# A change to a kernel

A Trainium2 kernel in Tile. Each change is traced through the code before it is run; then its result is given, and at the end why.

## The inputs

From the reference program:

~~~python
D_MODEL = 1024
BATCH = 1
SEQ = 512
DEPTH = 2
GRID_W = 64
CTX_LEN = 256
HEAD_DIM = 64
ROPE_BASE = 10000.0
EPS = 1e-6
NEG_INF = -1e30
Q_BLOCK = 128
NA_HEADS = 8
NA_WIN_R = 8
NA_WIN_C = 16
NA_QCB = 16
NA_KCB = 32
NA_WIDTH = NA_HEADS * HEAD_DIM
NA_SCALE = HEAD_DIM ** -0.5
MLA_HEADS = 8
MLA_Q_LORA = 384
MLA_KV_LORA = 256
MLA_NOPE = 64
MLA_ROPE = 32
MLA_V = 64
MLA_QK = MLA_NOPE + MLA_ROPE
MLA_WIDTH = MLA_HEADS * MLA_V
MLA_SCALE = MLA_QK ** -0.5
DIFF_HEADS = 4
DIFF_D = 64
DIFF_V = 2 * DIFF_D
DIFF_QK_WIDTH = DIFF_HEADS * 2 * DIFF_D
DIFF_WIDTH = DIFF_HEADS * DIFF_V
DIFF_SCALE = DIFF_D ** -0.5
N_BRANCH = 3
BRANCH_WIDTH = 512
IN_SPLITS = (NA_WIDTH, NA_WIDTH, NA_WIDTH,
             MLA_Q_LORA, MLA_KV_LORA, MLA_ROPE,
             DIFF_QK_WIDTH, DIFF_QK_WIDTH, DIFF_WIDTH,
             N_BRANCH * BRANCH_WIDTH, N_BRANCH * D_MODEL)
D_IN = sum(IN_SPLITS)
kernel_name = "hybrid_natten_mla_diffattn_prefix_dit"
~~~

The reference program's inputs, by name, type and shape:

~~~text
x: float32 [1, 512, 1024]
c: float32 [1, 1024]
ctx: float32 [1, 256, 1024]
c_ctx: float32 [1024]
norm_g: float32 [2, 1024]
w_ada: float32 [2, 1024, 3072]
b_ada: float32 [2, 3072]
w_in: float32 [2, 1024, 8352]
na_rpb: float32 [2, 8, 15, 31]
na_q_g: float32 [2, 64]
na_k_g: float32 [2, 64]
mla_cq_g: float32 [2, 384]
mla_ckv_g: float32 [2, 256]
w_uq: float32 [2, 384, 768]
w_ukv: float32 [2, 256, 1024]
mla_q_g: float32 [2, 96]
mla_k_g: float32 [2, 96]
diff_q_g: float32 [2, 64]
diff_k_g: float32 [2, 64]
diff_lq1: float32 [2, 64]
diff_lk1: float32 [2, 64]
diff_lq2: float32 [2, 64]
diff_lk2: float32 [2, 64]
diff_subln_g: float32 [2, 128]
w_br: float32 [2, 3, 512, 1024]
w_out: float32 [2, 1024, 1024]
~~~

## The kernel

This version passes the check below. Parts that the changes do not touch are left out, as marked.

~~~python
import math
from contextlib import ExitStack
import concourse.bass as bass
import concourse.tile as tile
from concourse import mybir
F32 = mybir.dt.float32
F32R = mybir.dt.float32r
AF = mybir.ActivationFunctionType
ALU = mybir.AluOpType
AX = mybir.AxisListType
P = 128
D = 1024
KT = 8
SEQ = 512
CTX = 256
NTOK = CTX + SEQ
NT = NTOK // P
DEPTH = 2
EPS = 1e-6
NA_SCALE = 64 ** -0.5
MLA_SCALE = 96 ** -0.5
DIFF_SCALE = 64 ** -0.5
NEG = -1e30
# ... lines 24 to 30 stand in the diff
C_N = 258
S_COSD, S_SIND, S_COSM, S_SINM = 0, 256, 512, 640
# ... lines 33 to 40 stand in the diff
    def __init__(self, ctx, tc, io):
        self.tc, self.nc, self.io = tc, tc.nc, io
        nc = self.nc
        self.cpool = ctx.enter_context(tc.tile_pool(name="cpool", bufs=1))
        self.lpool = ctx.enter_context(tc.tile_pool(name="lpool", bufs=2))
        self.wpool = ctx.enter_context(tc.tile_pool(name="wpool", bufs=1))
        self.ps = ctx.enter_context(tc.tile_pool(name="ps", bufs=1, space=bass.MemoryType.PSUM))
        self.dram = ctx.enter_context(tc.tile_pool(name="dram", bufs=1, space=bass.MemoryType.DRAM))
        self.nsplit = 0
        self.rowsd = {}
        self.uid = 0
        c = self.cst = self.cpool.tile([P, C_N], F32, name="cst")
        nc.sync.dma_start(c, io["cst"])
        self.ident = c[:, C_ID:C_ID + P]
        self.ones = c[:, C_ONE:C_ONE + P]
        self.nhalf = self.cpool.tile([P, 16], F32, name="nhalf")
        nc.gpsimd.memset(self.nhalf, -0.5)
        self.x1 = self.dram.tile([SEQ, D], F32, name="x1")
    def n(self, s):
        self.uid += 1
        return f"{s}_{self.uid}"
    def sc(self):
        return self.ps.tile([P, 1024], F32, tag="sc", bufs=self.NSC, name=self.n("sc"))
    def bk(self):
        return self.ps.tile([P, 512], F32, tag="bk", bufs=self.NBK, name=self.n("bk"))
    NSC, NBK, NPJ, NFL = 1, 2, 3, 1
    def fl(self):
        return self.ps.tile([P, 512], F32, tag="fl", bufs=self.NFL, name=self.n("fl"))
    def pj(self):
        return self.ps.tile([P, 512], F32, tag="pj", bufs=self.NPJ, name=self.n("pj"))
    def mm3(self, out, a, b, first, last):
        mm = self.nc.tensor.matmul
        mm(out, a[0], b[0], start=first, stop=False)
        mm(out, a[0], b[1], start=False, stop=False)
        mm(out, a[1], b[0], start=False, stop=last)
    def split(self, hi, lo, src, he="a", le=None):
        nc = self.nc
        if he == "a":
            nc.scalar.copy(hi, src)
        elif he == "v":
            nc.vector.tensor_copy(hi, src)
        else:
            nc.gpsimd.tensor_scalar(hi, src, 1.0, 0.0, ALU.mult, ALU.add)
        (nc.gpsimd if le == "g" else nc.vector).tensor_tensor(lo, src, f(hi), ALU.subtract)
    def gsplit(self, hi, lo, src, g):
        self.nc.scalar.activation(hi, src, AF.Copy, scale=g)
        self.nc.vector.scalar_tensor_tensor(lo, src, g, f(hi), ALU.mult, ALU.subtract)
    def unit(self, src, shape, gain=None, pool=None):
        nc = self.nc
        a, b = shape
        m = a * b
        st = self.wpool.tile([P, 768], F32, tag="ws", bufs=2, name=self.n("ws"))
        nc.sync.dma_start(st[:, :m], src.rearrange("p a b -> p (a b)"))
        w = self.wpool.tile([P, 2, 768], F32R, tag="w", bufs=5, name=self.n("w"))
        if gain is not None:
            for i in range(a):
                sl = slice(i * b, (i + 1) * b)
                nc.scalar.activation(w[:, 0, sl], st[:, sl], AF.Copy, scale=gain[:, i:i + 1])
                nc.vector.scalar_tensor_tensor(w[:, 1, sl], st[:, sl], gain[:, i:i + 1], f(w[:, 0, sl]), ALU.mult, ALU.subtract)
        else:
            self.nsplit += 1
            self.split(w[:, 0, :m], w[:, 1, :m], st[:, :m], "a", "g" if self.nsplit % 3 == 0 else "v")
        return [w[:, j, :m].rearrange("p (a b) -> p a b", a=a) for j in range(2)]
    def units(self, src, kstep, gain=None):
        _, k, nn = src.shape
        out = []
        for k0 in range(0, k, kstep):
            u = self.unit(src[:, k0:k0 + kstep, :], (kstep, nn), None if gain is None else gain[:, k0:k0 + kstep])
            out += [(u[0][:, i, :], u[1][:, i, :]) for i in range(kstep)]
        return out
    def rstd(self, out, ss, inv, cols):
        nc = self.nc
        nc.vector.tensor_scalar(out, ss, inv, EPS, ALU.mult, ALU.add)
        nc.gpsimd.tensor_tensor(out, out, self.nhalf[:, :cols], ALU.pow)
    def setup(self):
        nc, io = self.nc, self.io
        cc = self.cpool.tile([P, KT, 2], F32, name="cc")
        nc.sync.dma_start(cc, io["cc"])
# ... lines 119 to 128 stand in the diff
        pp = self.cpool.tile([P, PP_N], F32, name=f"pp{l}")
        nc.sync.dma_start(pp, io["pp"][l])
        g = self.cpool.tile([P, 4], F32, name=f"gg{l}")
        nc.vector.scalar_tensor_tensor(g[:, 0:1], pp[:, PP_NAQ:PP_NAQ + 1], NA_SCALE, pp[:, PP_NAK:PP_NAK + 1], ALU.mult, ALU.mult)
        nc.vector.memset(g[:, 1:2], 1.0)
# ... lines 134 to 140 stand in the diff
        r = self.lpool.tile([P, R_N], F32, tag="rows", bufs=1, name=f"rows{l}")
        nc.sync.dma_start(r, io["rp"][l])
        nc.vector.tensor_scalar(r[:, R_MK:R_MK + 32], r[:, R_MK:R_MK + 32], MLA_SCALE, None, ALU.mult)
        nc.vector.tensor_scalar(r[:, R_DK:R_DK + 64], r[:, R_DK:R_DK + 64], DIFF_SCALE, None, ALU.mult)
        lv = r[:, R_L:R_L + 256].rearrange("p (a b c) -> p a b c", a=2, b=2)
        pr = pool.tile([P, 2, 64], F32, tag="lamp", bufs=1, name=f"lamp{l}")
        nc.vector.tensor_tensor(pr, lv[:, :, 0, :], lv[:, :, 1, :], ALU.mult)
        e = self.lpool.tile([P, 2], F32, tag="lame", bufs=1, name=f"lame{l}")
        nc.vector.tensor_reduce(e, pr, AX.X, ALU.add)
        nc.scalar.activation(e, e, AF.Exp)
        nl = self.cpool.tile([P, 1], F32, name=f"nlam{l}")
        nc.vector.scalar_tensor_tensor(nl, e[:, 1:2], -Lp["lam_init"], e[:, 0:1], ALU.add, ALU.subtract)
        Lp["nlam"] = nl
        Lp["rows"] = r
    def ada_rows(self, l, ch, rows, pool, fast):
        nc, io = self.nc, self.io
        ps = self.bk() if fast else self.fl()
        w = io["w_ada"][l, ch]
# ... lines 159 to 214 stand in the diff
        nc, io = self.nc, self.io
        HL = DEPTH * 8
        E = self.dram.tile([HL, 8, 63, 8], F32, name="rpbE")
        self.biasd = self.dram.tile([HL, 3, P, 256], F32, name="rpbB")
# ... lines 219 to 231 left out
    def norm_tile(self, pool, xt):
        nc = self.nc
        junk = pool.tile([P, D], F32, tag="junk", bufs=1, name=self.n("junk"))
        ss = self.lpool.tile([P, 1], F32, tag="ssx", bufs=6, name=self.n("ssx"))
        nc.scalar.activation(junk, xt, AF.Square, accum_out=ss)
        self.rstd(ss, ss, 1.0 / D, 1)
        nc.vector.tensor_scalar(xt, xt, ss, None, ALU.mult)
    def hT_alloc(self, l):
        self.hctx = self.tc.tile_pool(name=f"hpool{l}", bufs=1, side="right")
        hpool = self.hctx.__enter__()
        self.h = [hpool.tile([P, KT, NTOK], F32R, tag=f"h{j}", name=f"h{l}_{j}") for j in range(2)]
    def make_h(self, l, pool, xn, s, ks=range(KT)):
        nc = self.nc
        A, B = self.L[l]["A"], self.L[l]["B"]
# ... lines 246 to 248 left out
        for k in ks:
            ps = self.bk() if k % 2 else self.pj()
            for t in range(ntl):
                nc.tensor.transpose(ps[:, t * P:(t + 1) * P], xn[t][:, k * P:(k + 1) * P], self.ident)
            tmp = pool.tile([P, 512], F32, tag="htmp", bufs=3, name=self.n("htmp"))[:, :w]
            hi, lo = (self.h[j][:, k, c0:c0 + w] for j in range(2))
            a, b = A[:, k, s:s + 1], B[:, k, s:s + 1]
            if k % 2:
                nc.vector.tensor_scalar(tmp, ps[:, :w], a, b, ALU.mult, ALU.add)
                self.split(hi, lo, tmp, "a", "g")
            else:
                nc.scalar.activation(tmp, ps[:, :w], AF.Identity, scale=a, bias=b)
                nc.gpsimd.tensor_scalar(hi, tmp, 1.0, 0.0, ALU.mult, ALU.add)
                nc.vector.tensor_tensor(lo, tmp, f(hi), ALU.subtract)
    def proj_tok(self, ps, ws, t):
        for k in range(KT):
            a = [self.h[j][:, k, t * P:(t + 1) * P] for j in range(2)]
            self.mm3(ps, a, ws[k], k == 0, k == KT - 1)
    def zgate(self, l, zi, sub, pool):
        nc, io = self.nc, self.io
        ws = self.units(io["w_z"][l, zi], 4)
        zs = pool.tile([P, NTOK], F32, tag="zs", bufs=2, name=self.n("zs"))
        for c0, w in self.cols(l):
            ps = self.fl()
            for k in range(KT):
                self.mm3(ps[:, :w], ws[k], [self.h[j][:, k, c0:c0 + w] for j in range(2)], k == 0, k == KT - 1)
            nc.scalar.activation(zs[:, c0:c0 + w], ps[:, :w], AF.Tanh, scale=0.5)
            nc.vector.scalar_tensor_tensor(zs[:, c0:c0 + w], zs[:, c0:c0 + w], 1.0, ps[:, :w], ALU.add, ALU.mult)
        return zs
    def cols(self, l):
        return ((0, 384), (384, 384)) if l == 0 else ((256, 512),)
    def proj_nd(self, l, kind, pr, pool, br):
        nc, io, Lp = self.nc, self.io, self.L[l]
        ws = self.units(io["w_qkv"][l, (0 if kind == "N" else 4) + pr], 2)
        qk = [pool.tile([P, 2, NTOK], F32R, tag="qk", name=self.n("qk")) for _ in range(2)]
        V = [pool.tile([P, 3, 256], F32R, tag="V", name=self.n("V")) for _ in range(2)]
        for tp in range(3):
            qks = []
            for t in (2 * tp, 2 * tp + 1):
                kv = l == 1 and t < 2
                o = P if kv else 0
# ... lines 290 to 306 stand in the diff
                    if t < 2:
                        nc.vector.tensor_tensor(q3, q3, br["G"][:, 2 - na:2].unsqueeze(2).to_broadcast([P, na, 2, 64]), ALU.mult)
                    else:
                        C, S = br["C"][:, t - 2], br["S"][:, t - 2]
                        t2 = pool.tile([P, 2, 2, 64], F32, tag="t2", name=self.n("t2"))
                        for x, y in ((0, 32), (32, 0)):
                            nc.gpsimd.tensor_tensor(t2[:, :, :, x:x + 32], q3[:, :, :, y:y + 32], S[:, :, x:x + 32].unsqueeze(2).to_broadcast([P, 2, 2, 32]), ALU.mult)
                        nc.vector.tensor_tensor(q3, q3, C.unsqueeze(2).to_broadcast([P, 2, 2, 64]), ALU.mult)
                        nc.vector.tensor_tensor(q3, q3, t2, ALU.add)
                qks.append(qn)
            kv = l == 1 and tp == 0
            pt = self.pj()
            for i, qn in enumerate(qks):
                for j in ((1,) if kv else (0, 1)):
                    nc.tensor.transpose(pt[:, j * 256 + i * P:j * 256 + (i + 1) * P], qn[:, j * P:(j + 1) * P], self.ident)
            c = slice(tp * 256, tp * 256 + 256)
            p3 = pt.rearrange("p (a t) -> p a t", a=2)
            if kind == "N":
                if not kv:
                    self.split(qk[0][:, 0, c], qk[1][:, 0, c], p3[:, 0])
                self.gsplit(qk[0][:, 1, c], qk[1][:, 1, c], p3[:, 1], Lp["g"][:, 0:1])
            else:
                o = 1 if kv else 0
                self.split(qk[0][:, o:, c], qk[1][:, o:, c], p3[:, o:])
        out = dict(V=V)
        out["q"] = lambda m, j, c0, w: qk[j][64 * m:64 * m + 64, 0, c0:c0 + w]
        out["k"] = lambda m, j, c0, w: qk[j][64 * m:64 * m + 64, 1, c0:c0 + w]
        if kind == "N":
            Vs = br["pool"].tile([P, 3, 256], F32R, tag="Vs", name=self.n("Vs"))
            nc.sync.dma_start(f(Vs[0:64, 0, :]), f(V[0][64:128, 2, :]))
            nc.sync.dma_start(f(Vs[0:64, 1:3, :]), f(V[1][64:128, 0:2, :]))
            nc.sync.dma_start(f(Vs[64:128, :, :]), f(V[1][0:64, :, :]))
            out["Vs"] = Vs
            out["bias"] = []
            for ty in range(3):
# ... lines 342 to 345 left out
                nc.gpsimd.tensor_tensor(bt[:, 0:2], bt[:, 0:2], bt[:, 2:3].to_broadcast([P, 2, 256]), ALU.add)
                out["bias"].append(bt)
        return out
    def vwrite(self, kind, vt, src):
        nc = self.nc
        if kind == "D":
            hi, lo, s = vt[:, 0:128], vt[:, 128:256], src
        else:
            v = vt.rearrange("p (a b) -> p a b", b=64)
            hi, lo = v[:, ::3, :], v[:, 1:3, :]
            s = src if len(src.shape) == 3 else src.rearrange("p (a b) -> p a b", b=64)
        nc.scalar.copy(hi, s)
        nc.vector.tensor_tensor(lo, s, f(hi), ALU.subtract)
    def mla_prep(self, l, pool, base):
# ... lines 360 to 366 stand in the diff
            C = pool.tile([P, 4, 32], F32, tag="mC" + nm, name=self.n("mC"))
            S = pool.tile([P, 4, 32], F32, tag="mS" + nm, name=self.n("mS"))
            g = r[:, o:o + 32]
            nc.gpsimd.tensor_tensor(C, cos, g.unsqueeze(1).to_broadcast([P, 4, 32]), ALU.mult)
            for a, b in ((0, 16), (16, 0)):
                nc.gpsimd.tensor_tensor(S[:, :, a:a + 16], sin[:, :, a:a + 16], g[:, b:b + 16].unsqueeze(1).to_broadcast([P, 4, 16]), ALU.mult)
            br["C" + nm], br["S" + nm] = C, S
        cq = self.dram.tile([NT, P, 2, 3, P], F32, name=f"cqd{l}")
        ck = self.dram.tile([NT, P, 2, 2, P], F32, name=f"ckd{l}")
        kr = pool.tile([P, NT, 32], F32, tag="kr", name=self.n("kr"))
        ssr = pool.tile([P, NT], F32, tag="ssr", name=self.n("ssr"))
        br.update(cq=cq, ck=ck, kr=kr, ssr=ssr)
        ws = self.units(io["w_ckv"][l], 2)
# ... lines 380 to 386 stand in the diff
            self.rstd(ss, ss, 1.0 / 256, 1)
            krt = kr[:, t, :]
            if t < 2:
                nc.vector.tensor_tensor(krt, ps[:, 256:288], r[:, R_MK:R_MK + 32], ALU.mult)
            else:
                t2 = pool.tile([P, 32], F32, tag="krt", name=self.n("krt"))
                C, S = br["Ck"][:, t - 2], br["Sk"][:, t - 2]
                nc.vector.tensor_tensor(krt, ps[:, 256:288], C, ALU.mult)
                nc.vector.tensor_tensor(t2[:, 0:16], ps[:, 272:288], S[:, 0:16], ALU.mult)
                nc.vector.tensor_tensor(t2[:, 16:32], ps[:, 256:272], S[:, 16:32], ALU.mult)
                nc.vector.tensor_tensor(krt, krt, t2, ALU.add)
            nc.vector.tensor_scalar(cn[:, 0:256], ps[:, 0:256], ss, None, ALU.mult)
            self.ctrans(pool, cn, ck, 2, t)
        ws = self.units(io["w_cq"][l], 2)
        for t in range(NT if l == 0 else 4):
# ... lines 402 to 408 stand in the diff
            nc.vector.tensor_scalar(cn[:, 0:384], ps[:, 0:384], ss, None, ALU.mult)
            self.ctrans(pool, cn, cq, 3, t)
        return br
    def ctrans(self, pool, cn, dst, nk, t):
        nc = self.nc
        pt = self.bk()
        for k in range(nk):
            nc.tensor.transpose(pt[:, k * P:(k + 1) * P], cn[:, k * P:(k + 1) * P], self.ident)
        v = pt[:, :nk * P].rearrange("p (k t) -> p k t", k=nk)
        ct = pool.tile([P, 2, nk, P], F32R, tag=f"c{nk}", name=self.n("ct"))
        nc.scalar.copy(ct[:, 0], v)
        nc.vector.tensor_tensor(ct[:, 1], v, f(ct[:, 0]), ALU.subtract)
        nc.sync.dma_start(dst[t], f(ct))
# ... lines 422 to 425 left out
    def proj_m(self, l, pr, pool, br):
        nc, io, Lp = self.nc, self.io, self.L[l]
        pp = Lp["pp"]
        wq = self.units(io["w_uq"][l, pr], 3, gain=pp[:, PP_CQ:PP_CQ + 3])
        wk = self.units(io["w_ukv"][l, pr], 2, gain=pp[:, PP_CKV:PP_CKV + 2])
        q, k = ([pool.tile([P, 2, NTOK], F32R, tag="qk", name=self.n("qk")) for _ in range(2)] for _ in range(2))
        V = [pool.tile([P, 3, 256], F32R, tag="V", name=self.n("V")) for _ in range(2)]
        g = Lp["g"][0:96, 1:2]
        for t in range(NT):
# ... lines 435 to 439 left out
                for i in range(3):
                    self.mm3(ps[:, 0:192], [cq[:, j, i, :] for j in range(2)], wq[i], i == 0, i == 2)
            ck = self.cload(br["pool"], br["ck"], 2, t)
# ... lines 443 to 469 stand in the diff
                else:
                    C, S = br["Cq"][:, t - 2].unsqueeze(1), br["Sq"][:, t - 2].unsqueeze(1)
                    t2 = pool.tile([P, 2, 2, 64], F32, tag="t2", name=self.n("t2"))[:, 0]
                    nc.gpsimd.tensor_tensor(t2[:, :, 0:16], x[:, :, 16:32], S[:, :, 0:16].to_broadcast([P, 2, 16]), ALU.mult)
                    nc.gpsimd.tensor_tensor(t2[:, :, 16:32], x[:, :, 0:16], S[:, :, 16:32].to_broadcast([P, 2, 16]), ALU.mult)
                    nc.gpsimd.tensor_tensor(x, x, C.to_broadcast([P, 2, 32]), ALU.mult)
                    nc.gpsimd.tensor_tensor(x, x, t2[:, :, 0:32], ALU.add)
            pt = self.pj()
            for j in range(4):
                if kv and j < 2:
                    continue
                nc.tensor.transpose(pt[0:96, j * P:(j + 1) * P], (qq if j < 2 else kn)[:, j % 2, 0:96], self.ident)
            p3 = pt[0:96].rearrange("p (a t) -> p a t", a=4)
            if not kv:
                self.split(q[0][0:96, :, tc_], q[1][0:96, :, tc_], p3[:, 0:2])
            self.gsplit(k[0][0:96, :, tc_], k[1][0:96, :, tc_], p3[:, 2:4], g)
        out = dict(V=V)
# ... lines 487 to 489 left out
    def attn(self, l, kind, pr, a, zs, pool, ud):
        for grp in (range(3) if l == 0 else (1, 2)):
            self.attn_group(l, kind, a, zs, pool, ud, grp)
    def vtile(self, a, tt, m):
        v = a["V"][tt // 3][:, tt % 3, :]
        return v[:, m * P:(m + 1) * P]
    def attn_group(self, l, kind, a, zs, pool, ud, grp):
        nc, Lp = self.nc, self.L[l]
# ... lines 498 to 503 left out
        def newpt():
            return [[pool.tile([P, 2, 256], F32R, tag="pt", name=self.n("pt")) for _ in range(2)] for _ in range(nkt // 2)]
        def trans(src, pts, j):
            for b0 in range(0, nkt, 4):
                n = min(4, nkt - b0)
                pt = self.bk()
                for i in range(n):
                    nc.tensor.transpose(pt[:, i * P:(i + 1) * P], src[:, (b0 + i) * P:(b0 + i + 1) * P], self.ident)
                for i in range(0, n, 2):
                    v = pt[:, i * P:(i + 2) * P].rearrange("p (k t) -> p k t", k=2)
                    h, lo = (pts[(b0 + i) // 2][x][:, :, j * P:(j + 1) * P] for x in range(2))
                    nc.scalar.copy(h, v)
# ... lines 516 to 521 left out
            p = pool.tile([P, 768], F32, tag="P", name=self.n("P"))[:, :nk]
# ... lines 523 to 533 left out
                nc.vector.tensor_tensor(s[:, :, 256:512], s[:, :, 256:512], a["bias"][QTYPE[qt - 2]][:, 0:2], ALU.add)
# ... lines 535 to 541 left out
            return pool.tile([P, 8], F32, tag="st", name=self.n("st"))
        full = [(0, 0, 256)] if isctx else [(0, 0, 512), (512, 512, 256)]
        if kind != "D":
            u = pool.tile([P, 256], F32, tag="ut", name=self.n("u"))
            if kind == "N" or isctx:
                pts = [newpt() for _ in range(2)]
                for j in range(2):
                    s = pair_scores(j)
                    st = newst()
# ... lines 551 to 555 left out
            else:
                for m in range(2):
                    pts = newpt()
                    for j in range(2):
                        s = self.sc()
                        scores(m, s, (2 * grp + j) * P, full)
                        st = newst()
# ... lines 563 to 566 left out
        else:
            pts = newpt()
            r0 = pool.tile([P, 2], F32, tag="r0", name=self.n("r0"))
            for j in range(2):
                st = newst()
# ... lines 572 to 595 left out
            u = pool.tile([P, 256], F32, tag="ut", name=self.n("u"))
            sq = pool.tile([P, 256], F32, tag="ut", name=self.n("dsq"))
            nc.scalar.activation(sq, o[:, 0:256], AF.Square)
            nc.vector.scalar_tensor_tensor(u, o[:, 0:256], Lp["g"][:, 2:3], zs[:, c0:c0 + 256], ALU.mult, ALU.mult)
            pn = self.bk()
            for j in range(2):
                mm(pn[:, j:j + 1], sq[:, j * P:(j + 1) * P], self.ones[:, 0:1], start=True, stop=True)
            st = newst()
            nc.vector.tensor_tensor(st[:, 0:2], r0, r0, ALU.mult)
            nc.vector.tensor_tensor(st[:, 0:2], st[:, 0:2], pn[:, 0:2], ALU.mult)
            nc.vector.tensor_scalar(st[:, 0:2], st[:, 0:2], 1.0 / P, EPS, ALU.mult, ALU.add)
            nc.gpsimd.tensor_tensor(st[:, 2:4], st[:, 0:2], self.nhalf[:, 0:2], ALU.pow)
            nc.vector.tensor_tensor(st[:, 2:4], st[:, 2:4], r0, ALU.mult)
            dg = pool.tile([P, 256], F32, tag="ut", name=self.n("dg"))
            for j in range(2):
                nc.vector.tensor_scalar(dg[:, j * P:(j + 1) * P], self.ident, st[:, 2 + j:3 + j], None, ALU.mult)
            pb = self.bk()
# ... lines 613 to 616 left out
        self.split(uh[:, 0, :], uh[:, 1, :], u, "g", "v")
        nc.sync.dma_start(ud[:, :, c0:c0 + 256], f(uh))
    def av2(self, kind, a, pts, pool, u, grp, m, nkt):
        nc = self.nc
        o = self.bk()
        ops = []
        for kt in range(nkt):
            ph = [pts[kt // 2][i][:, kt % 2, :] for i in range(2)]
            if kt < 2 or kind == "M":
# ... lines 626 to 637 left out
        tmp = pool.tile([P, 256], F32, tag="ut", name=self.n("ot"))
        mine, other = slice(64 * m, 64 * m + 64), slice(64 - 64 * m, 128 - 64 * m)
        nc.scalar.copy(tmp[mine, :], o[other, 0:256])
        nc.vector.tensor_tensor(u[mine, :], o[mine, 0:256], tmp[mine, :], ALU.add)
    def phase1(self, l):
        nc, tc, Lp = self.nc, self.tc, self.L[l]
        ud = self.dram.tile([3, 4, P, 2, NTOK], F32, name=f"ud{l}")
# ... lines 645 to 651 stand in the diff
            pool = _Pool(base, bufs)
            gms = list(range(24))
            if l == 0:
                ada = [(0, 4), (0, 5), (1, 2), (1, 0), (1, 3), (1, 1)]
            else:
                ada = [(1, 4), (1, 5)]
# ... lines 658 to 664 stand in the diff
                    kind, pr, a, zs = prev
                    self.attn(l, kind, pr, a, zs, pool, ud[BI[kind], pr])
                if it:
                    kind, pr = it[0], int(it[1])
                    if kind == "M":
# ... lines 670 to 673 left out
                if l == 0 and step == 0:
                    self.bias_gather(pool.tile([P, 512], F32, tag="th", name="zero")[:, 0:P])
                if prev:
                    for g in range(NGM[step - 1]):
# ... lines 678 to 683 left out
    def gm(self, l, i, pool):
        nc = self.nc
        ws = self.units(self.io["w_gm"][l, i], 4)
        for c0, w in self.cols(l):
            c = slice(c0, c0 + w)
            ps = self.fl()
            for k in range(KT):
                self.mm3(ps[:, :w], ws[k], [self.h[j][:, k, c] for j in range(2)], k == 0, k == KT - 1)
            th = pool.tile([P, 512], F32, tag="th", name=self.n("th"))[:, :w]
            nc.scalar.activation(th, ps[:, :w], AF.Tanh, scale=0.5)
            nc.sync.dma_start(self.th[i][:, c], th)
    def diff_tables(self, l, pool):
        nc = self.nc
        r = self.L[l]["rows"]
        G = r[:, R_DQ:R_DQ + 128].rearrange("p (a b) -> p a b", a=2)
        C = pool.tile([P, 4, 2, 64], F32, tag="dC", name=f"dC{l}")
# ... lines 700 to 706 stand in the diff
        for t in range(4):
            nc.gpsimd.tensor_tensor(C[:, t], G, cos[:, t].unsqueeze(1).to_broadcast([P, 2, 64]), ALU.mult)
            for a, b in ((0, 32), (32, 0)):
                nc.gpsimd.tensor_tensor(S[:, t, :, a:a + 32], G[:, :, b:b + 32], sin[:, t, a:a + 32].unsqueeze(1).to_broadcast([P, 2, 32]), ALU.mult)
        return dict(G=G, C=C, S=S)
    def phase2(self, l, ud):
        nc, tc, io = self.nc, self.tc, self.io
        t0 = 0 if l == 0 else 2
        with ExitStack() as es:
            pool = es.enter_context(tc.tile_pool(name=f"p2_{l}", bufs=1))
            y = [pool.tile([P, KT, NTOK], F32R, name=f"y{l}_{j}") for j in range(2)]
            with tc.tile_pool(name=f"p2u_{l}", bufs=1, side="right") as pu, tc.tile_pool(name=f"p2a_{l}", bufs=1) as pa:
                us = []
                for b in range(3):
                    for pr in range(4):
                        u = [(pu if b < 2 else pa).tile([P, NTOK], F32R, tag=f"uT{b}_{pr}_{j}", bufs=1, name=self.n("uT")) for j in range(2)]
# ... lines 723 to 725 left out
                for n in range(KT):
                    ths = []
                    wbs = []
                    for b in range(3):
                        th = pa.tile([P, NTOK], F32, tag="tht", bufs=3, name=self.n("tht"))
                        nc.sync.dma_start(th[:, t0 * P:], self.th[b * KT + n][:, t0 * P:])
                        ths.append(th)
                        wbs.append(self.units(io["w_br"][l, b, n], 4))
                    for c0, w in self.cols(l):
                        c = slice(c0, c0 + w)
                        yf = pa.tile([P, 512], F32, tag="yf", bufs=2, name=self.n("yf"))[:, :w]
                        for b in range(3):
                            pb = (self.bk, self.pj, self.fl)[b]()
                            for k in range(4):
                                self.mm3(pb[:, :w], wbs[b][k], [us[4 * b + k][j][:, c] for j in range(2)], k == 0, k == 3)
                            th = ths[b][:, c]
                            if b == 0:
                                nc.vector.scalar_tensor_tensor(yf, th, 1.0, pb[:, :w], ALU.add, ALU.mult)
                            else:
                                nc.vector.scalar_tensor_tensor(th, th, 1.0, pb[:, :w], ALU.add, ALU.mult)
                                nc.gpsimd.tensor_tensor(yf, yf, th, ALU.add)
                        self.split(y[0][:, n, c], y[1][:, n, c], yf, "a", "v")
# ... lines 748 to 755 stand in the diff
                for t in order:
                    x = pb_.tile([P, D], F32, tag=f"x{t}", name=f"xn{l}_{t}")
                    src = io["ctx"][t * P:(t + 1) * P] if t < 2 else (io["x"] if l == 0 else self.x1)[(t - 2) * P:(t - 1) * P]
                    nc.sync.dma_start(x, src)
                    xs[t] = x
                for ch in range(4):
                    ws = self.units(io["w_out"][l, ch], 2)
                    c = slice(ch * 256, ch * 256 + 256)
                    for t in order:
                        ps = (self.bk, self.pj, self.fl)[t % 3]()
                        for k in range(KT):
                            self.mm3(ps[:, 0:256], [y[j][:, k, t * P:(t + 1) * P] for j in range(2)], ws[k], k == 0, k == KT - 1)
                        tmp = pb_.tile([P, 256], F32, tag="xt", bufs=3, name=self.n("xt"))
                        nc.vector.tensor_tensor(tmp, ps[:, 0:256], gate[1 if t < 2 else 0][:, c], ALU.mult)
                        nc.gpsimd.tensor_tensor(xs[t][:, c], xs[t][:, c], tmp, ALU.add)
                for t in order:
# ... lines 772 to 781 left out
    def run(self):
        nc, tc, io = self.nc, self.tc, self.io
        with tc.tile_pool(name="start", bufs=1) as sp:
# ... lines 785 to 787 left out
            for t in range(NT):
                x = sp.tile([P, D], F32, tag=f"x{t}", name=f"x0_{t}")
                nc.sync.dma_start(x, io["ctx"][t * P:(t + 1) * P] if t < 2 else io["x"][(t - 2) * P:(t - 1) * P])
                xs.append(x)
# ... lines 792 to 804 stand in the diff
        for l in range(DEPTH):
            ud = self.phase1(l)
            self.hctx.__exit__(None, None, None)
            self.phase2(l, ud)
class _Pool:
    def __init__(self, pool, bufs):
        self.pool, self.bufs = pool, bufs
    def tile(self, shape, dt, tag, name, bufs=None):
        return self.pool.tile(shape, dt, tag=tag, name=name, bufs=self.bufs[tag] if bufs is None else bufs)
def _consts(np):
# ... lines 815 to 825 stand in the diff
    for co, so, dim in ((S_COSD, S_SIND, 64), (S_COSM, S_SINM, 32)):
        nf = dim // 4
        inv = np.float32(10000.0) ** (-np.arange(nf, dtype=np.float32) / np.float32(nf))
        ang = np.concatenate([row[:, None] * inv, col[:, None] * inv], -1).astype(np.float32)
        co_, si_ = np.cos(ang), np.sin(ang)
        for off, a, b in ((co, co_, co_), (so, -si_, si_)):
            full = np.concatenate([a, b], -1).reshape(4, P, dim).transpose(1, 0, 2)
            rope[:, off:off + 4 * dim] = full.reshape(P, 4 * dim)
    mask = np.zeros((P, 3, 256), np.float32)
    for ty, b in enumerate((0, 1, 3)):
        qc = b * 16 + np.arange(P) // 8
        kc = BAND[b] // 8 + np.arange(256) // 8
        cs = np.clip(qc - 8, 0, 48)
        inside = (kc[None] >= cs[:, None]) & (kc[None] < cs[:, None] + 16)
        mask[:, ty] = np.where(inside, 0.0, NEG)
    return c, selb, rope, mask
def _layout(np, i):
    a = {k: np.asarray(v) for k, v in i.items()}
    o = {}
    o["cst"], o["selb"], o["rope"], o["mask"] = _consts(np)
# ... lines 846 to 852 stand in the diff
    na = w[..., 0:1536].reshape(DEPTH, P, KT, 3, 4, P)
    df = w[..., 2208:3744].reshape(DEPTH, P, KT, 3, 4, P)
    o["w_qkv"] = np.concatenate([z.transpose(0, 4, 1, 2, 3, 5).reshape(DEPTH, 4, P, KT, 384) for z in (na, df)], 1)
    o["w_cq"] = w[..., 1536:1920]
    o["w_ckv"] = w[..., 1920:2208]
    o["w_z"] = w[..., 3744:5280].reshape(DEPTH, P, KT, 12, P).transpose(0, 3, 1, 2, 4)
    o["w_gm"] = w[..., 5280:8352].reshape(DEPTH, P, KT, 24, P).transpose(0, 3, 1, 2, 4)
    o["w_br"] = a["w_br"].reshape(DEPTH, 3, 4, P, KT, P).transpose(0, 1, 4, 3, 2, 5)
    o["w_out"] = kp(a["w_out"]).reshape(DEPTH, P, KT, 4, 256).transpose(0, 3, 1, 2, 4)
    o["w_uq"] = kp(a["w_uq"]).reshape(DEPTH, P, 3, 4, 192).transpose(0, 3, 1, 2, 4)
    o["w_ukv"] = kp(a["w_ukv"]).reshape(DEPTH, P, 2, 4, 256).transpose(0, 3, 1, 2, 4)
    o["rpb"] = a["na_rpb"].reshape(DEPTH * 8, 15, 31).transpose(0, 2, 1)
    pad = lambda g: np.concatenate([g, np.zeros((DEPTH, P - g.shape[-1]), np.float32)], -1)[..., None]
# ... lines 866 to 872 stand in the diff
    return {k: np.ascontiguousarray(v) for k, v in o.items()}
def kernel(**inputs):
    import numpy as _np
# ... lines 876 to 879 left out
    arrays, io = {}, {}
    for name, a in lay.items():
        arrays[f"in_{name}"] = a
        io[name] = nc.dram_tensor(f"in_{name}", a.shape, mybir.dt.from_np(a.dtype), kind="ExternalInput").ap()
    io["out"] = nc.dram_tensor("out_0", (SEQ, D), F32, kind="ExternalOutput").ap()
# ... lines 885 to 889 left out
    return _np.ascontiguousarray(out.reshape(64, 8, D).transpose(1, 0, 2).reshape(1, SEQ, D))
~~~

## The check

Each version is built for the chip and then run in the instruction-level simulator with its race detector on. The run must end, and the outputs must be finite and agree with the reference within bounds. A version can fail by a data race, a semaphore race, a deadlock, NaN or inf, wrong values, a read of memory that it has not written, or a refusal by the build. The simulator fills memory that was never written with NaN and refuses most reads of bytes that still belong to an earlier tile. Tile gives a tile its slot at its first write; tiles of one tag take their slots in the order in which the code first writes them, while other ready work may be reordered; a deadlock over slots is found when the kernel is built. The race detector takes semaphore waits and drains, with what follows from them, as order. Queue order serves between TensorE's matmuls and transposes, except in the row-tile case below; on another engine it does not order a compute instruction's write after an earlier compute instruction's read, whatever the distance. It also counts as data races, when nothing orders them, two engines on one PSUM bank and 32-partition quadrant, reads included; two matmuls from different row tiles of one tiling mode into one bank and quadrant; and two Pool instructions in which different Q7 cores both read or both write the same 16 partitions, the cores being counted from each operand's start partition. A wait on an engine's compute instruction covers its earlier compute instructions. Most reads of SBUF or PSUM bytes last written under another tensor's name are refused, padding included.

## Change 1, to the kernel above

~~~diff
--- before.py
+++ after.py
@@ -24,7 +24,7 @@
 BAND = (0, 64, 192, 256)
 QTYPE = (0, 1, 1, 2)
 OFFS = (0, -8, -16)
-NGM = (2, 1, 2, 1, 2, 2, 2, 2, 2, 2, 3, 3)
+NGM = (0, 2, 4) * 4
 C_ID = 0
 C_ONE = 128
 C_SEL = 256
@@ -33,8 +33,8 @@
 S_N = 768
 R_MQ, R_MK, R_DQ, R_DK, R_L = 0, 32, 64, 128, 192
 R_N = 448
-PP_NG, PP_NAQ, PP_NAK, PP_CKV, PP_CQ, PP_MQ, PP_MK, PP_SUB = 0, 8, 9, 10, 12, 15, 16, 17
-PP_N = 18
+PP_NG, PP_NAQ, PP_NAK, PP_CKV, PP_CQ, PP_MQ, PP_MK, PP_SUB, PP_BA = 0, 8, 9, 10, 12, 15, 16, 17, 18
+PP_N = 34
 def f(ap):
     return ap.bitcast(F32)
 class Mixer:
@@ -119,10 +119,9 @@
         th = self.cpool.tile([P, KT, 2], F32, name="cth")
         nc.scalar.activation(th, cc, AF.Tanh, scale=0.5)
         nc.vector.scalar_tensor_tensor(th, th, 1.0, cc, ALU.add, ALU.mult)
-        nc.vector.tensor_scalar(th, th, 0.5, None, ALU.mult)
-        self.sT = self.cpool.tile([P, KT, 4], F32R, name="sT")
-        nc.scalar.copy(self.sT[:, :, 0:2], th)
-        nc.vector.tensor_tensor(self.sT[:, :, 2:4], th, f(self.sT[:, :, 0:2]), ALU.subtract)
+        self.sT = self.cpool.tile([P, KT, 32], F32, name="sT")
+        nc.gpsimd.memset(self.sT, 0.0)
+        nc.vector.tensor_scalar(self.sT[:, :, 0:2], th, 0.5, None, ALU.mult)
         self.L = [self.layer_params(l) for l in range(DEPTH)]
     def layer_params(self, l):
         nc, io = self.nc, self.io
@@ -134,7 +133,8 @@
         nc.vector.scalar_tensor_tensor(g[0:64, 1:2], pp[0:64, PP_MQ:PP_MQ + 1], MLA_SCALE, pp[0:64, PP_MK:PP_MK + 1], ALU.mult, ALU.mult)
         lam_init = 0.8 - 0.6 * math.exp(-0.3 * l)
         nc.vector.tensor_scalar(g[:, 2:3], pp[:, PP_SUB:PP_SUB + 1], 1.0 - lam_init, None, ALU.mult)
-        return dict(pp=pp, g=g, lam_init=lam_init)
+        A, B = (self.cpool.tile([P, KT, 2], F32, name=f"{nm}{l}") for nm in "AB")
+        return dict(pp=pp, g=g, lam_init=lam_init, A=A, B=B)
     def layer_rows(self, l, pool):
         nc, io = self.nc, self.io
         Lp = self.L[l]
@@ -159,56 +159,48 @@
         for k in range(KT):
             if fast:
                 st = pool.tile([P, 512], F32, tag="fs", bufs=16, name=self.n("fs"))
-                nc.sync.dma_start(st, w[:, k])
-                wt = pool.tile([P, 2, 512], F32R, tag="fw", bufs=4, name=self.n("fw"))
-                self.split(wt[:, 0], wt[:, 1], st, "a", "v")
-                u = (wt[:, 0], wt[:, 1])
             else:
-                u = [x[:, 0, :] for x in self.unit(w[:, k:k + 1, :], (1, 512))]
-            for j in range(2):
-                nc.tensor.matmul(ps[0:4, :], self.sT[:, k, :], u[j], start=(k == 0 and j == 0), stop=(k == KT - 1 and j == 1))
-        nc.vector.tensor_copy(rows[0:4, :], ps[0:4, :])
+                st = self.wpool.tile([P, 768], F32, tag="ws", bufs=2, name=self.n("ws"))[:, :512]
+            nc.sync.dma_start(st, w[:, k])
+            g = 32 * (k % 4)
+            nc.tensor.matmul(ps[g:g + 32, :], self.sT[:, k, :], st, start=k < 4, stop=k >= 4, tile_position=(0, g))
+        nc.vector.tensor_copy(rows, ps)
     def ada_later(self, l, ch, pool):
-        if l not in self.rowsd:
-            self.rowsd[l] = self.dram.tile([6, 4, 512], F32, name=f"rowsd{l}")
         rows = pool.tile([P, 512], F32, tag="th", name=self.n("arow"))
         self.ada_rows(l, ch, rows, pool, False)
-        self.nc.sync.dma_start(self.rowsd[l][ch], rows[0:4, :])
-    def ada_load(self, l, ch, pool):
-        rows = pool.tile([5, 512], F32, tag="arow", bufs=2, name=self.n("arow"))
-        self.nc.sync.dma_start(rows[0:4, :], self.rowsd[l][ch])
-        self.nc.sync.dma_start(rows[4:5, :], self.io["b_ada"][l:l + 1, ch * 512:(ch + 1) * 512])
-        return rows
-    def ada_ss(self, l, hf, get):
+        if ch < 4:
+            self.ada_ss(l, ch, rows, self.fl())
+            return
+        if l not in self.rowsd:
+            self.rowsd[l] = self.dram.tile([2, 4, 2, 512], F32, name=f"rowsd{l}")
+        for g in range(4):
+            self.nc.sync.dma_start(self.rowsd[l][ch - 4, g], rows[32 * g:32 * g + 2, :])
+    def ada_ss(self, l, ch, rows, pt):
         nc = self.nc
         Lp = self.L[l]
-        if hf == 0:
-            Lp["A"] = self.lpool.tile([P, KT, 2], F32, tag="A", name=f"A{l}")
-            Lp["B"] = self.lpool.tile([P, KT, 2], F32, tag="B", name=f"B{l}")
-        sel = self.cst[0:5, C_SEL:C_SEL + 2]
-        for part, dst in ((1, Lp["A"]), (0, Lp["B"])):
-            rows = get(part * 2 + hf)
-            pt = self.bk()
-            for i in range(4):
-                nc.tensor.matmul(pt[:, 2 * i:2 * i + 2], rows[0:5, i * P:(i + 1) * P], sel, start=True, stop=True)
-            v = pt[:, 0:8].rearrange("p (k s) -> p k s", s=2)
-            d = dst[:, 4 * hf:4 * hf + 4, :]
-            if part == 1:
-                g = Lp["pp"][:, PP_NG + 4 * hf:PP_NG + 4 * hf + 4].unsqueeze(2).to_broadcast([P, 4, 2])
-                nc.vector.scalar_tensor_tensor(d, v, 1.0, g, ALU.add, ALU.mult)
-            else:
-                nc.vector.tensor_copy(d, v)
+        part, hf = ch // 2, ch % 2
+        sel = self.cst[:, C_SEL:C_SEL + 2]
+        for i in range(4):
+            nc.tensor.matmul(pt[:, 2 * i:2 * i + 2], rows[:, i * P:(i + 1) * P], sel, start=True, stop=True)
+        v = pt[:, 0:8].rearrange("p (k s) -> p k s", s=2)
+        col = lambda o: Lp["pp"][:, o + 4 * hf:o + 4 * hf + 4].unsqueeze(2).to_broadcast([P, 4, 2])
+        d = Lp["AB"[1 - part]][:, 4 * hf:4 * hf + 4, :]
+        nc.vector.tensor_tensor(d, v, col(PP_BA + 8 * part), ALU.add)
+        if part == 1:
+            nc.vector.scalar_tensor_tensor(d, d, 1.0, col(PP_NG), ALU.add, ALU.mult)
     def ada_gate(self, l, pool):
         nc = self.nc
         strs = (0, 1) if l == 0 else (0,)
         gate = [pool.tile([P, D], F32, tag=f"gate{s}", bufs=1, name=f"gate{l}_{s}") for s in strs]
-        selb = pool.tile([5, 2, P], F32, tag="selb", bufs=1, name=f"selb{l}")
+        selb = pool.tile([9, 2, P], F32, tag="selb", bufs=1, name=f"selb{l}")
         nc.sync.dma_start(selb, self.io["selb"])
         for hf in range(2):
-            rows = self.ada_load(l, 4 + hf, pool)
+            rows = pool.tile([9, 512], F32, tag="arow", bufs=2, name=self.n("arow"))
+            nc.sync.dma_start(rows[0:8, :], self.rowsd[l][hf].rearrange("g s n -> (g s) n"))
+            nc.sync.dma_start(rows[8:9, :], self.io["b_gate"][l:l + 1, hf * 512:(hf + 1) * 512])
             for s in strs:
                 ps = self.bk()
-                nc.tensor.matmul(ps, selb[:, s, :], rows[0:5, :], start=True, stop=True)
+                nc.tensor.matmul(ps, selb[:, s, :], rows[0:9, :], start=True, stop=True)
                 nc.scalar.mul(gate[s][:, hf * 512:(hf + 1) * 512], ps, 0.25)
         return gate
     def bias_gather(self, z):
@@ -290,17 +282,16 @@
                 ng = 2 if kv else 4
                 ps = self.pj()
                 self.proj_tok(ps[:, o:384], [(a[:, o:], b[:, o:]) for a, b in ws], t)
-                qn = pool.tile([P, 448], F32, tag="qn", name=self.n("qn"))
-                nc.scalar.copy(qn[:, o:256], ps[:, o:256])
+                qn = pool.tile([P, 384], F32, tag="qn", name=self.n("qn"))
                 self.vwrite(kind, V[t // 3][:, t % 3, :], ps[:, 256:384])
                 sq = pool.tile([P, 320], F32, tag="sq", name=self.n("sq"))
-                nc.scalar.activation(sq[:, o:256], qn[:, o:256], AF.Square)
+                nc.scalar.activation(sq[:, o:256], ps[:, o:256], AF.Square)
                 ss = pool.tile([P, 4], F32, tag="ss", name=self.n("ss"))
                 nc.vector.tensor_reduce(ss[:, :ng], sq[:, o:256].rearrange("p (a b) -> p a b", b=64), AX.X, ALU.add)
                 self.rstd(ss[:, :ng], ss[:, :ng], 1.0 / 64, ng)
                 r = ss[:, :ng].unsqueeze(2).to_broadcast([P, ng, 64])
                 v4 = lambda x: x[:, o:256].rearrange("p (a b) -> p a b", b=64)
-                nc.vector.tensor_tensor(v4(qn), v4(qn), r, ALU.mult)
+                nc.vector.tensor_tensor(v4(qn), v4(ps), r, ALU.mult)
                 if kind == "D":
                     q3 = qn[:, o:256].rearrange("p (a m b) -> p a m b", m=2, b=64)
                     na = ng // 2
@@ -360,7 +351,7 @@
         nc, io, Lp = self.nc, self.io, self.L[l]
         r = Lp["rows"]
         br = dict(pool=pool)
-        rt = base.tile([P, 448], F32, tag="qn", name=self.n("rt"))
+        rt = base.tile([P, 384], F32, tag="qn", name=self.n("rt"))
         nc.sync.dma_start(rt[:, 0:256], io["rope"][:, S_COSM:S_COSM + 256])
         cos, sin = (rt[:, o:o + 128].rearrange("p (t a) -> p t a", t=4) for o in (0, 128))
         for nm, o in (("q", R_MQ), ("k", R_MK)):
@@ -380,7 +371,7 @@
         for t in range(NT):
             ps = self.pj()
             self.proj_tok(ps[:, 0:288], ws, t)
-            junk = cn = base.tile([P, 448], F32, tag="qn", name=self.n("cn"))
+            junk = cn = base.tile([P, 384], F32, tag="qn", name=self.n("cn"))
             ss = pool.tile([P, 1], F32, tag="mss", name=self.n("mss"))
             nc.scalar.activation(junk[:, 0:256], ps[:, 0:256], AF.Square, accum_out=ss)
             nc.scalar.activation(junk[:, 256:288], ps[:, 256:288], AF.Square, accum_out=ssr[:, t:t + 1])
@@ -402,7 +393,7 @@
             t += 0 if l == 0 else 2
             ps = self.pj()
             self.proj_tok(ps[:, 0:384], ws, t)
-            junk = cn = base.tile([P, 448], F32, tag="qn", name=self.n("cn"))
+            junk = cn = base.tile([P, 384], F32, tag="qn", name=self.n("cn"))
             ss = pool.tile([P, 1], F32, tag="mss", name=self.n("mss"))
             nc.scalar.activation(junk[:, 0:384], ps[:, 0:384], AF.Square, accum_out=ss)
             self.rstd(ss, ss, 1.0 / 384, 1)
@@ -443,27 +434,27 @@
             for i in range(2):
                 self.mm3(ps[:, 192:448], [ck[:, j, i, :] for j in range(2)], wk[i], i == 0, i == 1)
             o = 192 if kv else 0
-            qn = pool.tile([P, 448], F32, tag="qn", name=self.n("qn"))
-            nc.scalar.copy(qn[:, o:448], ps[:, o:448])
-            self.vwrite("M", V[t // 3][:, t % 3, :], qn[:, 192:448].rearrange("p (h s d) -> p h s d", h=2, s=2)[:, :, 1, :])
-            kn = qn[:, 192:448].rearrange("p (h d) -> p h d", h=2)
+            qn = pool.tile([P, 384], F32, tag="qn", name=self.n("qn"))
+            kv4 = ps[:, 192:448].rearrange("p (h s d) -> p h s d", h=2, s=2)
+            self.vwrite("M", V[t // 3][:, t % 3, :], kv4[:, :, 1, :])
+            kn = qn[:, 192:384].rearrange("p (h d) -> p h d", h=2)
             qq = qn[:, 0:192].rearrange("p (h d) -> p h d", h=2)
             sq = pool.tile([P, 320], F32, tag="sq", name=self.n("sq"))
             ss = pool.tile([P, 4], F32, tag="ss", name=self.n("ss"))
             sk = sq[:, 192:320].rearrange("p (h d) -> p h d", h=2)
-            nc.scalar.activation(sk, kn[:, :, 0:64], AF.Square)
+            nc.scalar.activation(sk, kv4[:, :, 0, :], AF.Square)
             nc.vector.tensor_reduce(ss[:, 2:4], sk, AX.X, ALU.add)
             nc.vector.tensor_scalar(ss[:, 2:4], ss[:, 2:4], br["ssr"][:, t:t + 1], None, ALU.add)
             if not kv:
-                nc.scalar.activation(sq[:, 0:192], qn[:, 0:192], AF.Square)
+                nc.scalar.activation(sq[:, 0:192], ps[:, 0:192], AF.Square)
                 nc.vector.tensor_reduce(ss[:, 0:2], sq[:, 0:192].rearrange("p (h d) -> p h d", h=2), AX.X, ALU.add)
             o = 2 if kv else 0
             self.rstd(ss[:, o:4], ss[:, o:4], 1.0 / 96, 4 - o)
             rk = ss[:, 2:4].unsqueeze(2)
-            nc.vector.tensor_tensor(kn[:, :, 0:64], kn[:, :, 0:64], rk.to_broadcast([P, 2, 64]), ALU.mult)
+            nc.vector.tensor_tensor(kn[:, :, 0:64], kv4[:, :, 0, :], rk.to_broadcast([P, 2, 64]), ALU.mult)
             nc.gpsimd.tensor_tensor(kn[:, :, 64:96], br["kr"][:, t, :].unsqueeze(1).to_broadcast([P, 2, 32]), rk.to_broadcast([P, 2, 32]), ALU.mult)
             if not kv:
-                nc.vector.tensor_tensor(qq, qq, ss[:, 0:2].unsqueeze(2).to_broadcast([P, 2, 96]), ALU.mult)
+                nc.vector.tensor_tensor(qq, ps[:, 0:192].rearrange("p (h d) -> p h d", h=2), ss[:, 0:2].unsqueeze(2).to_broadcast([P, 2, 96]), ALU.mult)
                 x = qq[:, :, 64:96]
                 if t < 2:
                     nc.gpsimd.tensor_tensor(x, x, Lp["rows"][:, R_MQ:R_MQ + 32].unsqueeze(1).to_broadcast([P, 2, 32]), ALU.mult)
@@ -645,7 +636,7 @@
         BI = {"N": 0, "M": 1, "D": 2}
         self.th = self.dram.tile([24, P, NTOK], F32, name=f"thd{l}")
         self.th = self.dram.tile([24, P, NTOK], F32, name=f"thd{l}")
-        bufs = dict(qk=6, V=4, P=3, pt=8, zs=2, u=1, ut=4, sq=2, ss=4, qn=4, st=4, t2=2, r0=2, th=1,
+        bufs = dict(qk=6, V=4, P=3, pt=7, zs=2, u=1, ut=4, sq=2, ss=4, qn=4, st=4, t2=2, r0=2, th=1,
                     dC=1, dS=1, c2=1, c3=1, mss=4, krt=2, Vs=1, bias=2,
                     mCq=1, mSq=1, mCk=1, mSk=1, kr=1, ssr=1)
         with tc.tile_pool(name=f"p1_{l}", bufs=1) as base:
@@ -658,7 +649,7 @@
             step = 0
             br = {"D": self.diff_tables(l, pool), "N": dict(pool=pool), "M": self.mla_prep(l, pool, pool)}
             prev = None
-            order = ["M0", "N0", "M1", "N1", "M2", "N2", "M3", "N3", "D0", "D1", "D2", "D3"]
+            order = ["M0", "N0", "D0", "M1", "N1", "D1", "M2", "N2", "D2", "M3", "N3", "D3"]
             for it in order + [None]:
                 cur = None
                 if prev:
@@ -700,7 +691,7 @@
         S = pool.tile([P, 4, 2, 64], F32, tag="dS", name=f"dS{l}")
         cs = []
         for o in (S_COSD, S_SIND):
-            rt = pool.tile([P, 448], F32, tag="qn", name=self.n("rt"))
+            rt = pool.tile([P, 384], F32, tag="qn", name=self.n("rt"))
             nc.sync.dma_start(rt[:, 0:256], self.io["rope"][:, o:o + 256])
             cs.append(rt[:, 0:256].rearrange("p (t a) -> p t a", t=4))
         cos, sin = cs
@@ -748,8 +739,6 @@
             gate = self.ada_gate(l, pool)
             if l == 0:
                 self.layer_rows(1, pool)
-                for hf in range(2):
-                    self.ada_ss(1, hf, lambda ch: self.ada_load(1, ch, pool))
             with tc.tile_pool(name=f"p2b_{l}", bufs=1) as pb_:
                 order = (0, 1, 2, 3, 4, 5)[t0:]
                 xs = {}
@@ -792,13 +781,11 @@
             for t in range(NT):
                 self.norm_tile(sp, xs[t])
             self.layer_rows(0, sp)
-            def get(ch):
-                rows = sp.tile([5, 512], F32, tag="arow", bufs=2, name=self.n("arow"))
-                nc.sync.dma_start(rows[4:5, :], io["b_ada"][0:1, ch * 512:(ch + 1) * 512])
-                self.ada_rows(0, ch, rows, sp, True)
-                return rows
             for hf in range(2):
-                self.ada_ss(0, hf, get)
+                for ch in (2 + hf, hf):
+                    rows = sp.tile([P, 512], F32, tag="arow", bufs=2, name=self.n("arow"))
+                    self.ada_rows(0, ch, rows, sp, True)
+                    self.ada_ss(0, ch, rows, self.bk())
                 ks = range(4 * hf, 4 * hf + 4)
                 self.make_h(0, sp, xs[0:2], 1, ks)
                 self.make_h(0, sp, xs[2:6], 0, ks)
@@ -815,11 +802,11 @@
     c = np.zeros((P, C_N), np.float32)
     c[:, C_ID:C_ID + P] = np.eye(P)
     c[:, C_ONE:C_ONE + P] = 1.0
-    selb = np.zeros((5, 2, P), np.float32)
+    selb = np.zeros((9, 2, P), np.float32)
+    selb[8] = 1.0
     for s in range(2):
-        rows = np.array([s == 0, s == 1, s == 0, s == 1, 1], np.float32)
-        c[0:5, C_SEL + s] = rows
-        selb[:, s] = rows[:, None]
+        c[s::32, C_SEL + s] = 1.0
+        selb[s:8:2, s] = 1.0
     rope = np.zeros((P, S_N), np.float32)
     t = np.arange(SEQ)
     row, col = (t % 8).astype(np.float32), (t // 8).astype(np.float32)
@@ -846,7 +833,7 @@
     o["x"] = a["x"][0].reshape(8, 64, D).transpose(1, 0, 2).reshape(SEQ, D)
     o["ctx"] = a["ctx"][0]
     o["cc"] = np.stack([a["c"][0], a["c_ctx"]], -1).reshape(KT, P, 2).transpose(1, 0, 2)
-    o["b_ada"] = a["b_ada"]
+    o["b_gate"] = a["b_ada"][:, 2 * D:]
     kp = lambda w: w.reshape(DEPTH, -1, P, w.shape[-1]).transpose(0, 2, 1, 3)
     o["w_ada"] = kp(a["w_ada"]).reshape(DEPTH, P, KT, 6, 512).transpose(0, 3, 1, 2, 4)
     w = kp(a["w_in"])
@@ -866,7 +853,7 @@
     two = lambda g: np.concatenate([g, g], -1)[..., None]
     col = lambda g: g.reshape(DEPTH, -1, P).transpose(0, 2, 1)
     o["pp"] = np.concatenate([col(a["norm_g"]), two(a["na_q_g"]), two(a["na_k_g"]), col(a["mla_ckv_g"]), col(a["mla_cq_g"]),
-                              pad(a["mla_q_g"]), pad(a["mla_k_g"]), col(a["diff_subln_g"])], -1)
+                              pad(a["mla_q_g"]), pad(a["mla_k_g"]), col(a["diff_subln_g"]), col(a["b_ada"][:, :2 * D])], -1)
     rp = np.concatenate([a["mla_q_g"][:, 64:], a["mla_k_g"][:, 64:], a["diff_q_g"], a["diff_k_g"],
                          a["diff_lq1"], a["diff_lk1"], a["diff_lq2"], a["diff_lk2"]], -1)
     o["rp"] = np.broadcast_to(rp[:, None, :], (DEPTH, P, R_N))
~~~

### Trace

1. The diff, hunk by hunk.
- `NGM`: gm units per step, now 0,2,4 repeated.
- `PP_BA`=18, `PP_N`=34: `pp` gains 16 bias columns.
- `setup`: `sT` becomes F32 [P,8,32], memset on GpSimd, columns 0:2 written on VectorE.
- `layer_params`: `A`, `B` move to `cpool`.
- `ada_rows`: fp32 column-tiled matmuls into one bank (`bk` or `fl`); tag `ws` used directly; full copy to `rows`.
- `ada_later`/`ada_ss`/`ada_gate`: `ada_load` removed; `rowsd` [2,4,2,512]; `selb`, `arow` get 9 partitions.
- `proj_nd`, `proj_m`: `qn` 384 wide, reads straight from `pj` PSUM.
- `mla_prep`, `diff_tables`: `qn` 448 to 384.
- `phase1`: `pt` bufs 8 to 7; new `order`.
- `phase2`, `run`: `ada_ss` calls moved.
- `_consts`, `_layout`: selectors, `b_gate`, `pp` columns.

2. `sT`. The memset and the `tensor_scalar` write one tile, which Tile tracks. `0.5*(tanh(c/2)+1)*c` is the same silu. Columns 2..31 are zero.

3. `ada_rows` accumulation. k=0..3 give g=0,32,64,96 with `start=True`; k=4..7 give the same g with `start=False`. Does a later start clear an earlier group? The Trainium skill, PSUM — Partial Sum Buffer, states that the first matmul clears bits only over the quadrants it writes, and that groups in different quadrants of a bank are independent. The same page allows column tiles to share a bank. All have row position 0, so no row-tile pair exists. `tile_position=(0, g)` equals the output start partition. All 128 partitions × 512 columns are written before `tensor_copy(rows, ps)`. Whether an fp32 matmul with M=32 is accepted at columns 32..96, the Trainium skill does not say; this stays a risk.

4. `ada_ss` values. `c[s::32, C_SEL+s]=1` sums partitions s, 32+s, 64+s, 96+s, the four partial sums. ch=2: part 1, hf 0, `Lp["AB"[0]]`=A, bias `PP_BA+8`=26..29, which is `b_ada` columns 1024..1535, scale. ch=1: part 0, hf 1, B[4:8], columns 22..25, shift. `pp` count: 8+1+1+2+3+1+1+1=18, plus 16 = 34, matching `PP_N`. `tensor_tensor(d, v, col)` has one PSUM input. The `fl` slot (one buf): the `ada_rows` tile is released by its copy, then the `ada_ss` tile is written; no cycle arises.

5. Layer 1's A and B. The list `[(0,4),(0,5),(1,2),(1,0),(1,3),(1,1)]` fills all four halves during phase 1 of layer 0, under separate names `A1`, `B1`, before `phase2`. The consuming lines are left out. `NGM` sums to 24, as the old tuple did.

6. `ada_gate`. `rowsd[l][ch-4, g]` takes `rows[32g:32g+2]`; the load flattens to row 2g+s; `selb[s:8:2, s]` picks those rows and row 8 adds `b_gate`. Both halves ch=4,5 are written for each layer. Indices agree.

7. `proj_nd` and `proj_m`. `qn[:, o:256]` is first written by the multiply from `ps`, then read. In `proj_m`, `kn` is [P,2,96] over 192:384; columns 0:64 come from VectorE, 64:96 from GpSimd with SBUF operands only. With `kv`, `ps[:, 0:192]` is read only under `if not kv`. ScalarE and VectorE share the bank, but within one tile, which Tile serialises. `pj` has 3 bufs: for a `tp`, two `ps` tiles are read without waiting on `pt`, so holding them longer cannot cycle. `cn[:, 0:384]` fits exactly.

8. `pt` slots, demand. `newpt` makes 2 × (nkt//2) tiles, each written by `trans`.
- Kind M or D, latent group: `full` covers 768 keys, nkt=6, so 6 tiles. Branch M calls `newpt` inside `for m`, and head 0's tiles can release before head 1 writes. 6 ≤ 7.
- Context group: 256 keys, nkt=2, two `newpt` = 4 tiles.
- Kind N, latent group: the bias is added at `s[:, :, 256:512]`, so a head has 512 keys (256 context, 256 band), nkt=4 if counted as above; the line setting `nkt` is left out. `pts = [newpt() for _ in range(2)]` gives 2×2×2 = 8 tiles, equal to the old `pt=8`.

9. Are all 8 live together? The loop is `for j in range(2): s = pair_scores(j)`. `trans(src, pts, j)` writes `pts[..][x][:, :, j*P:(j+1)*P]`, so trip j=0 writes the first half of every tile of both heads and trip j=1 the second half. `av2` reads `pts[kt // 2][i][:, kt % 2, :]`, both halves, so no tile of head 0 releases before j=1. The calls in lines 551 to 555 are left out; `pair_scores` yields both heads per j, and both lists are made before the loop.

10. Slots by hand with 7 bufs. j=0, head 0: tiles 1..4 take slots 0..3. j=0, head 1: tiles 5,6,7 take slots 4..6. Tile 8 (the lo part of key tiles 2,3) needs a release.

11. Can j=1 of head 0 be reordered ahead to free tiles 1..4? Those writes are not first writes, so tag order does not bar them. They need `pair_scores(1)`, which needs the single `sc` slot (`NSC`=1). That slot frees once the j=0 scores are read by the exp into `P` tiles (3 bufs), and the bias add shows `s` holds both heads. This does not depend on tile 8. So `P` tiles: (j0,m0) released, (j0,m1) released after its transposes into `bk`, which complete without tile 8. The suspicion of step 10 therefore moves to `bk`.

12. `bk` slots, `NBK`=2. The `bk` tile of (j0,m1) stays held, because the subtract into tile 8 reads it. One slot remains. (j1,m0) takes it, is copied into tiles 1..4, and releases. Next in tag order is either `av2`'s `o` for head 0 or the `bk` of (j1,m1). If (j1,m1) comes first, its writes into tiles 5..8 include tile 8's second half, and tile 8 has no slot; both `bk` slots are then held, `o = self.bk()` never gets one, tiles 1..4 never release: a cycle. If `av2` for head 0 is issued before `trans` of (j1,m1), the cycle opens. A loop over j containing both heads, followed by `av2`, gives the first order; the deciding lines are left out.

13. New `order`. `Vs` (1 buf) and `bias` (2) are no longer pressed harder: N steps are three apart. `qk`=6: M holds 4, N or D 2, and M is never adjacent to M. D3→none, D0→M1: 2+4=6, fits. The ud index `BI[kind], pr` is order-independent.

14. Weighing. The data paths of steps 2 to 7 close. The tile count of 8 against 7 slots, with `bk` at 2, points to a slot cycle in the first latent group of N0, found at build time on every schedule. It rests on nkt=4 and the natural call order. A refusal of the fp32 column-tiled matmul is possible and would come earlier, but nothing printed shows it. The forecast is a deadlock.

Verdict before the run: it deadlocks (chance of passing: 22 in 100).

### Result

The version deadlocked.

~~~text
DeadlockException: Deadlock detected!
Tile rows1_12356 (needed by I-12357, InstDMACopy from kernel.py::142) is waiting for a slot of tag 'rows' of pool 'lpool' (bufs=1); all of that tag's slots are held by rows0_156.
Tile pt_419_2261 (needed by I-2303, InstTensorTensor from kernel.py::507) is waiting for a slot of tag 'pt' of pool 'p1_0' (bufs=7); all of that tag's slots are held by pt_412_2254, pt_413_2255, pt_414_2256, pt_415_2257, pt_416_2258, pt_417_2259, pt_418_2260.
Tile bk_432_2346 (needed by I-2347, InstMatmult from kernel.py::628) is waiting for a slot of tag 'bk' of pool 'ps' (bufs=2); all of that tag's slots are held by bk_425_2295, bk_431_2337.
Tile bias_843_4627 (needed by I-4628, InstDMACopy from kernel.py::335) is waiting for a slot of tag 'bias' of pool 'p1_0' (bufs=2); all of that tag's slots are held by bias_841_4619, bias_842_4623.
Tile P_456_2463 (needed by I-2464, InstActivation from kernel.py::514) is waiting for a slot of tag 'P' of pool 'p1_0' (bufs=3); all of that tag's slots are held by P_448_2408, P_450_2421, P_454_2450.
Tile sc_533_2991 (needed by I-2992, InstMatmult from kernel.py::73) is waiting for a slot of tag 'sc' of pool 'ps' (bufs=1); all of that tag's slots are held by sc_452_2434.
Tile ct_633_3434 (needed by I-3435, InstDMACopy from kernel.py::415) is waiting for a slot of tag 'c3' of pool 'p1_0' (bufs=1); all of that tag's slots are held by ct_626_3389.
Tile V_616_3341 (needed by I-3364, InstTensorCopy from kernel.py::348) is waiting for a slot of tag 'V' of pool 'p1_0' (bufs=4); all of that tag's slots are held by V_349_1853, V_350_1854, V_473_2535, V_474_2536.
Tile ct_634_3445 (needed by I-3446, InstDMACopy from kernel.py::415) is waiting for a slot of tag 'c2' of pool 'p1_0' (bufs=1); all of that tag's slots are held by ct_627_3400.
[cut]
~~~

## Trying a fix

Steps 10 to 12 found this. The message's 'pt' entry shows the eighth tile, pt_419_2261, waiting behind pt_412_2254 to pt_418_2260, and bk_432_2346 behind bk_425_2295 and bk_431_2337. The change's `pt=7` set it off; the pair needs eight slots again.

~~~diff
--- before.py
+++ after.py
@@ -637,5 +637,5 @@
         self.th = self.dram.tile([24, P, NTOK], F32, name=f"thd{l}")
         self.th = self.dram.tile([24, P, NTOK], F32, name=f"thd{l}")
-        bufs = dict(qk=6, V=4, P=3, pt=7, zs=2, u=1, ut=4, sq=2, ss=4, qn=4, st=4, t2=2, r0=2, th=1,
+        bufs = dict(qk=6, V=4, P=3, pt=8, zs=2, u=1, ut=4, sq=2, ss=4, qn=4, st=4, t2=2, r0=2, th=1,
                     dC=1, dS=1, c2=1, c3=1, mss=4, krt=2, Vs=1, bias=2,
                     mCq=1, mSq=1, mCk=1, mSk=1, kr=1, ssr=1)
~~~

With eight `pt` slots the blocked subtract can run and free its `bk` tile. The slot adds 2048 bytes per partition. Against the passing version, `sT` costs 896 more and both `pp` tiles 128, while four `qn` tiles save 1024, so phase 1 should fit as before. The new `order` and the column-tiled matmuls remain risks; a pass is likely. Chance of passing: 82 in 100.

The patched version passed the check.

The run confirms that eight `pt` slots end the deadlock and that the kernel fits, order and column tiling included; it does not prove each hunk alone, and the patched version was not run on a chip. The patch cures the fault for the check and adds no ordering. It gives up only the change's saving of one `pt` slot, 2048 bytes per partition. The try's byte counts agree with the printed shapes.

## Why change 1 failed

The rule: a tag needs as many slots as tiles are written before the first of them can be released, unless the releasing reader can run without the rest. Here that reader, `av2`, opens with `o = self.bk()`, so it shares `bk` with the writers of the waiting tile, and `NBK` is 2. The same `newpt` and `av2` lines stand in the passing kernel, protected by `pt=8`.

On a chip. The build stops while the instructions are being ordered, so no program exists and nothing reaches a chip.

The trace in hindsight. The forecast of a deadlock was right; steps 8 and 12 decided it. Both rested on left-out lines (`nkt`=4 and the call order), which the message supports.

Step 8's context count of two `newpt` holds for kinds M and N only. Kind D calls `newpt` once and needs 2 tiles there, which does not touch the forecast.

The doubt of step 3 is settled for the check: the patched version keeps `tile_position=(0, g)` and passed.

To carry over. When a change lowers a tag's `bufs` or adds tiles to the tag, count for every branch the tiles of that tag written before the first one is released, and check whether the releasing reader needs the waiting tile itself, or a slot of another small tag held by writers of the waiting tile.
